# A change to a kernel

A Trainium2 kernel in raw Bass. Each change is traced through the code before it is run; then its result is given, and at the end why.

## The inputs

From the reference program:

~~~python
D_MODEL = 1024
BATCH = 1
SEQ = 1024
DEPTH = 1
DEC_BATCH = 1
DEC_SEQ = 32
PAST_LEN = 256
CHUNK = 64
QBLK = 128
H_A = 4
HD_A = 64
W_A = H_A * HD_A
H_I = 4
D_I = 32
TOPK_MAX = 256
H_B = 4
DK_B = 48
DV_B = 96
W_B = H_B * DV_B
GATE_RANK = 16
GLA_TAU = 16.0
H_C = 4
HD_C = 96
W_C = H_C * HD_C
CONV_W = 4
D_MIX = W_A + W_B + W_C
N_EXPERTS = 16
N_GROUPS = 4
EXPERTS_PER_GROUP = N_EXPERTS // N_GROUPS
TOP_K_EXPERTS = 2
D_EXPERT = 256
ALPHA = float((2 * DEPTH) ** 0.25)
BETA = float((8 * DEPTH) ** -0.25)
LN_EPS = 1e-5
_IN_SIZES = (W_A, W_A, W_A, H_I * D_I, D_I, H_I, H_B * DK_B, H_B * DK_B, W_B, W_B, GATE_RANK, W_C, W_C, W_C)
P_IN = sum(_IN_SIZES)
_IN_SPLITS = tuple(int(s) for s in np.cumsum(_IN_SIZES)[:-1])
F32 = jnp.float32
kernel_name = 'hybrid_dsa_gla_mlstm_moe_stream_step'
~~~

The reference program's inputs, by name, type and shape:

~~~text
x_prompt: float32 [1, 1024, 1024]
x_sample: float32 [1, 32, 1024]
cache_k: float32 [1, 1, 256, 4, 64]
cache_v: float32 [1, 1, 256, 4, 64]
cache_kidx: float32 [1, 1, 256, 32]
state_gla: float32 [1, 1, 4, 48, 96]
state_mlstm_C: float32 [1, 1, 4, 96, 96]
state_mlstm_n: float32 [1, 1, 4, 96]
state_mlstm_m: float32 [1, 1, 4]
state_conv: float32 [1, 1, 3, 384]
ln0_g: float32 [1024]
ln0_b: float32 [1024]
w_in: float32 [1, 1024, 3252]
w_gla_a2: float32 [1, 16, 192]
b_gla_a: float32 [1, 192]
g_gla: float32 [1, 384]
conv_w: float32 [1, 4, 384]
conv_b: float32 [1, 384]
w_mq: float32 [1, 4, 96, 96]
w_mk: float32 [1, 4, 96, 96]
w_if: float32 [1, 1152, 8]
b_if: float32 [1, 8]
g_mlstm: float32 [1, 384]
w_out: float32 [1, 1024, 1024]
ln1_g: float32 [1, 1024]
ln1_b: float32 [1, 1024]
w_router: float32 [1024, 16]
b_router: float32 [16]
w_exp_gate: float32 [1, 16, 1024, 256]
w_exp_up: float32 [1, 16, 1024, 256]
w_exp_down: float32 [1, 16, 256, 1024]
ln2_g: float32 [1, 1024]
ln2_b: float32 [1, 1024]
~~~

## The kernel

This version passes the check below. Parts that the changes do not touch are left out, as marked.

~~~python
import concourse.bass as bass
from concourse import mybir
from contextlib import ExitStack
import math
F32 = mybir.dt.float32
U32 = mybir.dt.uint32
I32 = mybir.dt.int32
U16 = mybir.dt.uint16
ALU = mybir.AluOpType
ACT = mybir.ActivationFunctionType
AX = mybir.AxisListType
D = 1024
KD = D // 128
SEQ, SMP, PAST = 1024, 32, 256
NPT = SEQ // 128
NT = NPT + 1
CHUNK = 64
H = 4
HA, WA = 64, 256
DI = 32
TOPK_P = min(256, SEQ // 4)
TOPK_S = min(256, (PAST + SMP) // 4)
DK, DV, WB = 48, 96, 384
RANK, TAU = 16, 16.0
HC, WC, CW = 96, 384, 4
P_IN = 3 * WA + H * DI + DI + H + 2 * H * DK + 2 * WB + RANK + 3 * WC
NE, NG, EPG, FF = 16, 4, 4, 256
ALPHA = 2.0 ** 0.25
EPS = 1e-5
CAP = 160
TOKENS = SEQ + SMP
MORE = -(-(TOKENS - CAP) // 128)
SLOTS = CAP + 128 * MORE
CB = CAP - 128
QB = 128 // CB
HALF = CAP // 2
DQ = D // QB
NW = 4
SPARE = 128
NEG = -1.0e30
BITS_FROM = 512
IG = 32
GR = IG + H
OUTSIDE = -3.0e38
CUTS = [0, 512, 932, 1316, 1700, 2100, 2484, 2868, P_IN]
NCUT = len(CUTS) - 1
WCUT = max(b - a for a, b in zip(CUTS, CUTS[1:]))
QS = 128 // SMP
def quarters(j):
    w = CUTS[j + 1] - CUTS[j]
    return [0, 128, 256, 384, w] if j == 1 else [w * q // QS for q in range(QS + 1)]
def tokens(t):
    return 128 if t < NPT else SMP
def keys(t):
    return 128 * (t + 1) if t < NPT else PAST + SMP
def selects(t):
    return keys(t) > (TOPK_P if t < NPT else TOPK_S)
def by_bits(t):
    return t < NPT and keys(t) >= BITS_FROM
def score_units(t):
    if not selects(t):
        return []
    return [(h, a, min(512, keys(t) - a)) for a in range(0, keys(t), 512) for h in range(H)]
def units_before(t):
    return sum(len(score_units(u)) for u in range(t))
def key_blocks(t):
    return -(-keys(t) // 128)
def block_groups(t):
    return [(b, min(4, key_blocks(t) - b)) for b in range(0, key_blocks(t), 4)]
def groups_before(t):
    return sum(len(block_groups(u)) for u in range(t)) * H
def semaphores(nc, ctx):
    sems = {}
    def S(name):
        if name not in sems:
            sems[name] = nc.alloc_semaphore(name)
        return sems[name]
    def give_back():
        nc.clear_and_free_semaphores(list(sems.values()))
        nc.all_engine_barrier()
    ctx.callback(give_back)
    return S
def build(nc, a, o):
    ctx = ExitStack()
    with ctx:
        x1_d = nc.dram_tensor("x1_rows", [TOKENS + SPARE, D], F32, kind="Internal").ap()
        acc_d = nc.dram_tensor("sum_rows", [TOKENS + SPARE, D], F32, kind="Internal").ap()
        slot_d = nc.dram_tensor("slot_tokens", [NE * SLOTS, 2], I32, kind="Internal").ap()
        em_d = nc.dram_tensor("expert_rows_more", [NE * 128 * MORE, D], F32, kind="Internal").ap()
        def keep(name, shape, dt=F32):
            return ctx.enter_context(nc.sbuf_tensor(name, shape, dt))
        ident = keep("ident", [128, 128])
        expert = keep("expert", [128, NT, 2])
        before = keep("before", [128, NT, 2])
        token_gate = keep("token_gate", [128, NT, 2, 2])
        ps = [ctx.enter_context(nc.psum_tensor(f"bank_pair{i}", [128, 1024], F32)) for i in range(4)]
        ones = keep("ones", [128, 1])
        chosen_sum = keep("chosen_sum", [128, NE])
        win = keep("win", [128, NWIN, KD // 2, WCUT])
        trunk(nc, a, o, win, ident, ones, chosen_sum, expert, before, token_gate, ps, x1_d, acc_d, slot_d)
        experts(nc, a, o, win, ident, ones, chosen_sum, expert, before, token_gate, ps, x1_d, acc_d, slot_d, em_d)
SLOTS_T = 18
ORDER = [0, 1, 7, 4, 5, 2, 3, 6]
def weave(strands, begins=None, slots=SLOTS_T):
    for s in range(slots):
        for strand, begin in zip(strands, begins or [0] * len(strands)):
            if s >= begin:
                next(strand, None)
    for strand in strands:
        assert next(strand, "over") == "over"
CUT_SLOT = [2 * c + 2 for c in range(NCUT)]
LN0_SLOT = 11
CHOOSE_SLOT = 2
PLACE_SLOT = 3
TURN_SLOT = [6, 8]
SCORE_SLOT = [10, 10, 12, 12, 14, 14, 16, 16]
ROUNDS = [0, 1, 1, 2, 2, 3, 2, 3, 2, 3, 2, 2, 4, 2, 2, 1, 0, 0]
NWIN = 3
FOLD_SLOT = 14
SAMPLE_BEGIN = 10
def attend_slots(t):
    return range(SLOTS_T) if t < NPT else [s for s in range(SLOTS_T) if s not in (8, 9)]
def logit_slot(t):
    return [0, 1, 4, 5] if t < NPT else [0, 0, 2, 2]
def prob_slot(t, h, v):
    return ([1, 3, 6, 7] if v == 0 else [4, 5, 8, 9])[h] if t < NPT else h + 1
def group_at(t, h, v):
    return groups_before(t) + 2 * (len(block_groups(t)) * (h // 2) + v) + h % 2
YA_SLOT = 6
def bank_uses(t):
    uses = [("x", 0), ("x", 1)]
    for s in range(1, SLOTS_T):
        if s in CUT_SLOT:
            uses.append(("cut", CUT_SLOT.index(s)))
        if s in TURN_SLOT:
            uses.append(("turn", TURN_SLOT.index(s)))
        uses += [("score", v) for v in range(len(score_units(t))) if SCORE_SLOT[v] == s]
    return uses
def use(t, what, which):
    return 2 + sum(len(bank_uses(u)) for u in range(t)) + bank_uses(t).index((what, which))
def trunk(nc, a, o, win, ident, ones, chosen_sum, expert, before, token_gate, ps, x1_d, acc_d, slot_d):
    ctx = ExitStack()
    S = semaphores(nc, ctx)
    x0_d = nc.dram_tensor("x0_rows", [TOKENS, D], F32, kind="Internal").ap()
    with ctx:
        def sb(name, shape, dt=F32):
            return ctx.enter_context(nc.sbuf_tensor(name, shape, dt))
        upper = sb("upper", [128, 128])
        picked = sb("picked", [128, 128])
        mid_p = sb("mid_p", [128, 128])
        mid_s = sb("mid_s", [SMP, SMP])
        half_p = sb("half_p", [128, 2])
        half_s = sb("half_s", [SMP, 2])
        minmask = sb("minmask", [128, 128])
        iota16 = sb("iota16", [128, NE])
        group16 = sb("group16", [128, NE])
        tok_id = token_gate[:, :, :, 0].bitcast(I32)
        gatew = token_gate[:, :, :, 1]
        pexp = sb("pexp", [128, 4])
        w_out = sb("w_out", [128, KD, D])
# ... lines 161 to 209 left out
        idx8 = sb("idx8", [128, 8], U32)
        slots_i = sb("slots_i", [128, NT, 2], I32)
        small = sb("small", [128, 288])
        glrT = sb("glrT", [RANK + 1, 128])
        lg = sb("lg", [128, H, 64])
        gtmp = sb("gtmp", [128, 2, H * DK])
        dec = sb("dec", [128, 2, H * 64])
        ecol = sb("ecol", [128, 2, 2])
        qk = sb("qk", [128, 2, H, 64])
        qkT = sb("qkT", [128, 2 + H, 128])
        att = sb("att", [128, H, 128])
        gS = {g: sb(f"gS_{g}", [128, 2, DV]) for g in "ps"}
        gS2 = sb("gS2", [128, 2, DV])
        yb = sb("yb", [128, WB])
        eg, eo = sb("eg", [128, WB]), sb("eo", [128, WC])
        ccx = sb("ccx", [HC, H, CW - 1 + 128])
        xconv = att[0:HC]
        H_DVE = 3
        conv_tmp = yb[0:HC, 0:128 * (H - H_DVE)].rearrange("p (h n) -> p h n", n=128)
        uT = sb("uT", [HC, H, 128])
        qcT, kcT = sb("qcT", [HC, H, 128]), sb("kcT", [HC, H, 128])
        kc = sb("kc", [128, H, HC])
        decay = sb("decay", [HC, H])
        mw = sb("mw", [128, H, 128])
        mp = sb("mp", [128, H, 128])
        cS = {g: sb(f"cS_{g}", [HC, H, HC + 1]) for g in "ps"}
        m0 = {g: sb(f"m0_{g}", [H, 1]) for g in "ps"}
        wif = mw[0:HC, 0, 0:24 * H].rearrange("p (b g) -> p b g", g=2 * H)
        row_f, row_ln, row_i, row_m = [mw[0:H, r, :] for r in range(H)]
        row_c, row_w = [mp[0:H, r, :] for r in range(2)]
        scv = small[0:HC, 100:100 + H * (CW - 1)].rearrange("p (h j) -> p h j", h=H)
        Z = [ps[0][:, 0:512], ps[0][:, 512:1024]]
        RA, RB = ps[1][:, 0:512], ps[1][:, 512:1024]
        SC = ps[2]
        logit_bank = lambda t, h: SC if t < NPT else Z[h % 2]
        route_bank = lambda t: MA if t < NPT - 1 else Z[0]
        TA, MA = ps[3][:, 0:512], ps[3][:, 512:1024]
        bc = lambda v: v.partition_broadcast(128)
        cache_loads = [(cach[:, :, 0:WA], a["cache_k"][0, 0].rearrange("(b p) h d -> p b (h d)", p=128))]
        cache_loads += [(cach[:, :, WA + DI * h:WA + DI * h + DI], a["cache_kidx"][0, 0].rearrange("(b p) d -> p b d", p=128)) for h in range(H)]
        vec_loads = [
            (a2b[0:RANK, :], a["w_gla_a2"][0]), (a2b[RANK:RANK + 1, :], a["b_gla_a"]),
            (ggla[:], bc(a["g_gla"][0])), (gml[:], bc(a["g_mlstm"][0])),
            (br[:], bc(a["b_router"])),
            (vc[:], a["cache_v"][0, 0].rearrange("(b p) h d -> p b (h d)", p=128)),
            (ln1g[:], bc(a["ln1_g"][0])), (ln1b[:], bc(a["ln1_b"][0])),
        ]
        vec_loads += [(cw[:, h, :], a["conv_w"][0][:, HC * h:HC * h + HC].rearrange("j d -> d j")) for h in range(H)]
        late_loads = []
        late_loads += [(wgv[HC:HC + 1, 0, 0:H], a["b_if"][:, H:2 * H]), (wgv[HC:HC + 1, 0, IG:GR], a["b_if"][:, 0:H])]
        late_loads += [(wr[:, :, 0:NE], a["w_router"].rearrange("(k p) e -> p k e", p=128))]
        N_VEC = len(vec_loads) + len(late_loads)
        fold_loads = [(wmq[:], a["w_mq"][0].rearrange("h d e -> d h e")), (wmk[:], a["w_mk"][0].rearrange("h d e -> d h e")),
                      (wif[:], a["w_if"][0].rearrange("(b d) g -> d b g", d=HC))]
        N_STATE = 1 + H + 2 + H
        grp = lambda t: "p" if t < NPT else "s"
        STAT0, MV0, RSTD0, NB0 = 0, 12, 14, 15
        STAT1, MV1, RSTD1, NB1 = 16, 28, 30, 31
        AMAX, ANEG, ASUM, AINV = 32, 36, 40, 44
        GMS, GRSTD = 52, 56
        DEN, EM, REC, MMS, MRSTD = 80, 84, 88, 92, 96
        RS, RSEL, RPAIR, RGS, RTOP, RF = 112, 128, 144, 168, 176, 184
        RIN, RSELM, RO, RSUM, RSCR = 192, 208, 224, 256, 272
        sm = lambda n, i, w=1: small[0:n, i:i + w]
        h4 = lambda bank, p, n: bank[0:p, :].rearrange("p (h n) -> p h n", h=H)[:, :, 0:n]
        zbank = lambda i: Z[i % 2]
        def tile_strands(f_attend, f_route, f_recur, f_project, f_select, f_fold):
            weave([f_project(0), f_fold()])
            for t in range(NT - 1):
                weave([strand(u) for strand, u in ((f_attend, t - 1), (f_route, t - 2), (f_recur, t), (f_project, t + 1),
                                                   (f_select, t)) if 0 <= u < NT])
            t = NPT
            weave([f_attend(t - 1), f_route(t - 2), f_recur(t), f_select(t), f_route(t - 1), f_attend(t), f_route(t)],
                  [0, 0, 0, 0, SLOTS_T, SAMPLE_BEGIN, SAMPLE_BEGIN + len(attend_slots(t))],
                  SAMPLE_BEGIN + len(attend_slots(t)) + SLOTS_T)
        def nothing(t=0):
            return iter(())
        block = ctx.enter_context(nc.Block())
        @block.sync
        def _(sp):
            def load_x(t):
                n = tokens(t)
                if t >= 2:
                    sp.wait_ge(S(f"x0_stored{t % 2}"), 16 * (t // 2))
                    sp.wait_ge(S("p_ps"), use(t - 2, "x", 1) + 1)
                src = a["x_prompt"][0, 128 * t:128 * t + n] if t < NPT else a["x_sample"][0]
                sp.dma_start(x0[0:n, t % 2, :], src).then_inc(S(f"x_loaded{t % 2}"), 16)
            def project(t):
# ... lines 298 to 302 left out
                for s in range(SLOTS_T):
                    if half < 2 * NCUT:
# ... lines 305 to 315 left out
                        half += 1
                    if t == 0 and s == 1:
                        with nc.allow_non_contiguous_dma("small vectors"):
                            for dst, src in fold_loads:
# ... lines 320 to 324 left out
                    if s == 2:
                        sp.wait_ge(S("x0_ready"), t + 1)
                        sp.dma_start(x0_d[128 * t:128 * t + n], x0[0:n, t % 2, :]).then_inc(S(f"x0_stored{t % 2}"), 16)
                    if s == 16 and t == 0:
                        sp.wait_ge(S("consts"), 1)
                        with nc.allow_non_contiguous_dma("small vectors"):
                            for dst, src in late_loads:
                                sp.dma_start(dst, src).then_inc(S("vec_loaded"), 16)
                    if s == 8:
# ... lines 334 to 336 left out
                        sp.dma_start(iout[0, 0, r0:r0 + n], zix[0:n, H * DI:H * DI + DI]).then_inc(S("kv_stored"), 16)
                    if s == 15 and t >= NPT - 1:
                        sp.wait_ge(S("p_copied"), use(t, "cut", ORDER.index(5)) + 1)
                        sp.dma_start(cout[0, 0], zc[n - 3:n, :]).then_inc(S("conv_stored"), 16)
                    if s == 4 and t + 2 < NT:
                        load_x(t + 2)
                    yield
            def attend(t):
                n = tokens(t)
                for s in range(SLOTS_T):
                    if s == 10:
                        sp.wait_ge(S("pT_ps"), groups_before(t + 1))
                        if t + 2 >= NT:
                            sp.wait_ge(S(f"x0_stored{t % 2}"), 16 * (t // 2 + 1))
                        if t == NPT:
                            sp.wait_ge(S("x1_stored"), 16 * t)
                            sp.wait_ge(S("x1T_ps"), 2 * t)
                        sp.dma_start(x1[0:n], x0_d[128 * t:128 * t + n]).then_inc(S("x0_back"), 16)
                    yield
# ... lines 356 to 385 left out
        def _(pool):
            G = nc.gpsimd
            n_step = [0]
            def step(ins):
                n_step[0] += 1
                ins.then_inc(S("pool_step"), 1)
                pool.wait_ge(S("pool_step"), n_step[0])
            def keep_where(out, base, pattern, mult, fill, op=ALU.is_ge):
                return G.affine_select(out=out, in_=out, compare_op=op, fill=fill, base=base,
                                       pattern=pattern, channel_multiplier=mult)
# ... lines 396 to 405 left out
            def norm_scale(n, mv, rstd, nb, out_sem):
                step(G.tensor_tensor(sm(n, rstd), sm(n, mv + 1), pexp[0:n, 0:1], ALU.pow))
                G.tensor_scalar(sm(n, nb), sm(n, mv), sm(n, rstd), -1.0, ALU.mult, ALU.mult).then_inc(S(out_sem), 1)
            def ln0(t):
                n = tokens(t)
                xt = x0[0:n, t % 2, :]
                pool.wait_ge(S("ln0_stats"), t + 1)
                norm_scale(n, MV0, RSTD0, NB0, "ln0_scale")
                pool.wait_ge(S("x_normed"), t + 1)
                if t == 0:
                    pool.wait_ge(S("ln0_loaded"), 32)
                step(G.tensor_tensor(xt, xt, ln0g[0:n], ALU.mult))
                G.tensor_tensor(xt, xt, ln0b[0:n], ALU.add).then_inc(S("x0_ready"), 1)
# ... lines 419 to 540 left out
            def project(t):
                n = tokens(t)
                units = score_units(t)
                for s in range(SLOTS_T):
                    if s == 0 and t == 0:
                        ln0(0)
                        constants()
                    for v in range(len(units)):
                        if SCORE_SLOT[v] == s:
# ... lines 550 to 553 left out
                            if h == 0:
                                pool.wait_ge(S("lm_ready"), H * (t - 1))
                            ins = G.tensor_scalar(r if h else sc, r, zw[0:n, t % 2, h:h + 1], None, ALU.mult)
                            if h:
# ... lines 558 to 560 left out
                            pool.wait_ge(S("rel_used"), u + 1)
                    if s == LN0_SLOT and t + 1 < NT:
                        ln0(t + 1)
                    yield
# ... lines 565 to 569 left out
        def _(act):
            A = nc.scalar
            n_step = [0]
            def step(ins):
                n_step[0] += 1
                ins.then_inc(S("act_step"), 1)
                act.wait_ge(S("act_step"), n_step[0])
# ... lines 577 to 581 left out
            def evacuate(i, copies):
                act.wait_ge(S("p_ps"), i + 1)
                for out, in_ in copies:
                    last = copy(out, in_)
                last.then_inc(S("p_copied"), 1)
            def ln0(t):
                xt = x0[0:tokens(t), t % 2, :]
                act.wait_ge(S("ln0_scale"), t + 1)
                A.activation(xt, xt, ACT.Identity, bias=sm(tokens(t), NB0), scale=sm(tokens(t), RSTD0)).then_inc(S("x_normed"), 1)
            def cut(t, c):
                n, j, i = tokens(t), ORDER[c], use(t, "cut", c)
                w = CUTS[j + 1] - CUTS[j]
                zp = zbank(i)[0:n, 0:w]
                if t == 0 and c == 0:
                    act.wait_ge(S("consts"), 1)
                if t:
# ... lines 598 to 633 left out
            def project(t):
# ... lines 635 to 637 left out
                for s in range(SLOTS_T):
# ... lines 639 to 660 left out
                    for v in range(len(units)):
                        if SCORE_SLOT[v] == s:
# ... lines 663 to 667 left out
                            A.activation(rel[0:n, u % 2, 0:w], zbank(i)[0:n, 0:w], ACT.Relu, scale=DI ** -0.5).then_inc(S("p_copied"), 1)
                    if s == LN0_SLOT and t + 1 < NT:
                        ln0(t + 1)
                    yield
# ... lines 672 to 685 left out
            def attend(t):
                n, K = tokens(t), keys(t)
                gb, groups = groups_before(t), block_groups(t)
                def spread(h, v):
# ... lines 690 to 701 left out
                for s in attend_slots(t):
                    for h in [h for h in range(H) if logit_slot(t)[h] == s]:
                        act.wait_ge(S("lm_ready"), H * t + h + 1)
                        A.activation(probs(t, h)[0:n, 0:K], probs(t, h)[0:n, 0:K], ACT.Exp, bias=sm(n, ANEG + h), scale=HA ** -0.5,
                                     accum_out=sm(n, ASUM + h)).then_inc(S("probs_ready"), 1)
                    if s < 10:
                        for h, v in [(h, v) for h in range(H) for v in range(len(groups)) if prob_slot(t, h, v) == s]:
                            spread(h, v)
                    if t == NPT and s == YA_SLOT:
                        act.wait_ge(S("pv_done"), groups_before(t + 1) // 2)
                        copy(yaS[:], h4(MA, 128, n)[:, 0:2]).then_inc(S("ya_saved"), 1)
                    for g in (0, 1) if s == 10 else ():
                        act.wait_ge(S("yT_ps"), 2 * t + g + 1)
                        if t:
                            act.wait_ge(S("parts_ps"), 4 * t)
                        k0 = 2 if g == 0 and t == NPT else 0
                        copy(yT[:, 4 * g + k0:4 * g + 4, 0:n], h4((MA, TA)[g], 128, n)[:, k0:4]).then_inc(S("yT_ready"), 1)
                    if s == 13:
# ... lines 720 to 725 left out
            def route(t):
                n = tokens(t)
                for s in range(SLOTS_T):
                    if s == 0:
                        act.wait_ge(S("parts_ps"), 4 * (t + 1))
                        copy(picked[:, 0:n], route_bank(t)[:, 0:n]).then_inc(S("parts_ready"), 1)
                    if s == 1:
                        act.wait_ge(S("route_ps"), t + 1)
                        A.activation(sm(n, RS, NE), route_bank(t)[0:n, 128:128 + NE], ACT.Exp, scale=-1.0).then_inc(S("route_exp"), 1)
                    yield
# ... lines 736 to 805 left out
        def _(dve):
            V = nc.vector
            n_step = [0]
            def step(ins):
                n_step[0] += 1
                ins.then_inc(S("dve_step"), 1)
                dve.wait_ge(S("dve_step"), n_step[0])
            def tell(ins, name, value):
                ins.then_inc(S(name), 1)
                dve.wait_ge(S(name), value)
            TT, TS, STT = V.tensor_tensor, V.tensor_scalar, V.scalar_tensor_tensor
            def stats(src, n, stat, mv, out_sem):
                V.bn_stats(sm(n, stat, 6), src[:, 0:512])
                step(V.bn_stats(sm(n, stat + 6, 6), src[:, 512:1024]))
                step(V.bn_aggr(sm(n, mv, 2), sm(n, stat, 12).rearrange("p (a b) -> p a b", a=2)))
                TS(sm(n, mv + 1), sm(n, mv + 1), EPS, None, ALU.add).then_inc(S(out_sem), 1)
            def ln0(t):
                if t == 0:
                    dve.wait_ge(S("ident_ready"), 1)
                dve.wait_ge(S(f"x_loaded{t % 2}"), 16 * (t // 2 + 1))
                if t:
                    dve.wait_ge(S("x_normed"), t)
                stats(x0[0:tokens(t), t % 2, :], tokens(t), STAT0, MV0, "ln0_stats")
            def project(t):
                for s in range(SLOTS_T):
                    if s == 0 and t == 0:
                        ln0(0)
                    if s == LN0_SLOT - 1 and t + 1 < NT:
                        ln0(t + 1)
                    yield
            def bits_begin(n, K, sc):
                count, sign2, sign, want = [found[0:n, i:i + 1] for i in range(1, 5)]
                V.memset(least[0:n], 2.0)
                step(TS(mark[0:n, 0:K], sc, 0.0, None, ALU.is_ge, ALU.add, accum_out=count))
                step(TS(sign2, count, float(TOPK_P), 2.0, ALU.is_ge, ALU.mult))
                TS(sign, sign2, -1.0, None, ALU.add)
                step(TS(want, sign2, (2 * TOPK_P - K - 1) / 2, float(K - TOPK_P + 1), ALU.mult, ALU.add))
                step(TS(sc, sc, sign, None, ALU.mult))
            def bits_next(n, K, sc, i):
                count, accept, want = found[0:n, 1:2], found[0:n, 5:6], found[0:n, 4:5]
                part, weight = (least_hi[0:n], 1 << (14 - i)) if i < 15 else (least_lo[0:n], 1 << (30 - i))
                step(TS(mark[0:n, 0:K], sc, least[0:n], None, ALU.is_ge, ALU.add, accum_out=count))
                step(TS(accept, count, want, float(weight), ALU.is_ge, ALU.mult))
                if i == 14:
                    V.memset(least_lo[0:n], 1 << 15)
                step(STT(out=part, in0=accept, scalar=-max(weight / 2, 1.0), in1=part, op0=ALU.add, op1=ALU.add))
            def bits_end(n, K, sc):
                count, sign, edge = found[0:n, 1:2], found[0:n, 3:4], found[0:n, 6:7]
                m = mark[0:n, 0:K]
                TS(edge, least[0:n], sign, None, ALU.mult)
                step(TS(sc, sc, sign, None, ALU.mult))
                step(TS(m, sc, edge, None, ALU.is_gt, ALU.add, accum_out=count))
                step(TS(m, sc, edge, None, ALU.is_equal))
                step(V.tensor_tensor_scan(m, m, m, count, ALU.add, ALU.max))
                step(TS(m, m, float(TOPK_P), None, ALU.is_gt))
                step(STT(out=m, in0=sc, scalar=edge, in1=m, op0=ALU.is_ge, op1=ALU.is_gt))
                step(STT(out=sc, in0=sc, scalar=edge, in1=m, op0=ALU.is_gt, op1=ALU.max))
                step(TS(sc, sc, -1.0, -NEG, ALU.add, ALU.mult))
            def select(t):
                n, K = tokens(t), keys(t)
                sc = score[0:n, t % 2, 0:K]
                if t < NPT:
                    corner = score[0:CHUNK, t % 2, K - CHUNK:K]
                rounds = 31 if by_bits(t) else (TOPK_P if t < NPT else TOPK_S) // 8 if selects(t) else 0
                for s in range(SLOTS_T):
                    if s == 0:
                        if t == 0:
                            dve.wait_ge(S("slots_cleared"), 48)
                        if selects(t):
                            dve.wait_ge(S("rel_used"), units_before(t + 1))
                        if t < NPT and not selects(t):
                            step(V.memset(sc, 0.0))
                        if t < NPT:
# ... lines 879 to 882 left out
                    for i in range(rounds * sum(share[:s]) // sum(share), rounds * sum(share[:s + 1]) // sum(share)):
                        if by_bits(t):
                            bits_next(n, K, sc, i)
                        else:
                            step(V.max(top8[0:n], sc))
                            step(V.match_replace(sc, top8[0:n], sc, NEG))
                    if s == SLOTS_T - 1 and by_bits(t):
                        bits_end(n, K, sc)
                    elif s == (SLOTS_T if t < NPT else SAMPLE_BEGIN) - 1 and selects(t):
                        step(TS(sc, sc, NEG, NEG, ALU.not_equal, ALU.mult))
                    yield
            def attend(t):
                n, K = tokens(t), keys(t)
                ng = len(block_groups(t))
                for s in attend_slots(t):
# ... lines 898 to 901 left out
                    for h in [h for h in range(H) if logit_slot(t)[h] == s]:
                        dve.wait_ge(S("logits_ps"), H * t + h + 1)
                        if 0 < t < NPT and h == 0:
                            dve.wait_ge(S("x1_stored"), 16 * t)
                            dve.wait_ge(S("x1T_ps"), 2 * t)
                        if h == 1 and 0 < t < NPT:
                            dve.wait_ge(S("route_ps"), t)
                        if h >= 2:
                            dve.wait_ge(S("pT_ps"), group_at(t, h - 2, ng - 1) + 1)
                        if t == 0 and h == 0:
                            dve.wait_ge(S("p_ps"), 2)
                        step(V.tensor_tensor_reduce(probs(t, h)[0:n, 0:K], logit_bank(t, h)[0:n, 0:K], score[0:n, t % 2, 0:K], 1.0, -3.0e38,
                                                    ALU.add, ALU.max, sm(n, AMAX + h)))
                        TS(sm(n, ANEG + h), sm(n, AMAX + h), -HA ** -0.5, None, ALU.mult).then_inc(S("lm_ready"), 1)
                    if s == 13:
                        dve.wait_ge(S("x0_back"), 16 * (t + 1))
                        for q in range(QS) if t == NPT else ():
                            dve.wait_ge(S("wo_ps"), 2 * t + 2)
                            cs = slice(D // QS * q, D // QS * (q + 1))
                            tell(STT(out=x1[0:n, cs], in0=x1[0:n, cs], scalar=ALPHA, in1=SC[SMP * q:SMP * q + SMP, 0:D // QS],
                                     op0=ALU.mult, op1=ALU.add), "residual_done", 2 * t + q + 1)
                        for c in range(2) if t < NPT else ():
                            dve.wait_ge(S("wo_ps"), 2 * t + c + 1)
                            cs = slice(512 * c, 512 * c + 512)
                            tell(STT(out=x1[0:n, cs], in0=x1[0:n, cs], scalar=ALPHA, in1=SC[0:n, cs],
                                     op0=ALU.mult, op1=ALU.add), "residual_done", 2 * t + c + 1)
                        stats(x1[0:n], n, STAT1, MV1, "ln1_stats")
# ... lines 929 to 933 left out
            def route(t):
                for s in range(SLOTS_T):
                    if s == CHOOSE_SLOT:
                        choose(t)
                    if s == PLACE_SLOT:
                        place(t)
                    yield
# ... lines 941 to 975 left out
            def place(t):
                n = tokens(t)
                dve.wait_ge(S("pos_ps"), t + 1)
                for k in range(2):
                    step(V.tensor_tensor_reduce(sm(n, RSCR, NE), RB[0:n, 0:NE], sm(n, RO + NE * k, NE), 1.0, -1.0,
                                                ALU.mult, ALU.add, before[0:n, t, k:k + 1]))
                step(STT(out=sm(n, RF + 6, 2), in0=expert[0:n, t, :], scalar=float(SLOTS), in1=before[0:n, t, :], op0=ALU.mult, op1=ALU.add))
                step(V.tensor_copy(slots_i[0:n, t, :], sm(n, RF + 6, 2)))
                TT(chosen_sum[0:n], chosen_sum[0:n], sm(n, RSUM, NE), ALU.add).then_inc(S("slots_ready"), 1)
            def recur(t):
# ... lines 986 to 989 left out
                for s in range(SLOTS_T):
                    if s == 0 and t == 0:
                        dve.wait_ge(S("consts"), 1)
                        dve.wait_ge(S("vec_loaded"), 16 * N_VEC)
# ... lines 994 to 1094 left out
        def _(pe):
            E = nc.tensor
            mmul = E.matmul
            n_step = [0]
            def step(ins):
                n_step[0] += 1
                ins.then_inc(S("pe_step"), 1)
                pe.wait_ge(S("pe_step"), n_step[0])
            tr = lambda out, in_: E.transpose(out, in_, ident[0:in_.shape[0], 0:in_.shape[0]])
            def four(src, n, g):
                bank = (TA, MA)[g]
                for k in range(4):
                    last = tr(bank[:, 128 * k:128 * k + n], src[:, 512 * g + 128 * k:512 * g + 128 * k + 128])
                return last
            def bank(i):
                if i >= 2:
                    pe.wait_ge(S("p_copied"), i - 1)
                return zbank(i)
# ... lines 1113 to 1166 left out
                            zb = bank(use(t, "score", v))
                            if v == 0:
                                pe.wait_ge(S("p_copied"), use(t, "turn", 1) + 1)
                            mmul(zb[0:n, 0:w], qiT[DI * h:DI * h + DI, 0:n], ki[DI * h:DI * h + DI, k0:k0 + w],
                                 start=True, stop=True).then_inc(S("p_ps"), 1)
                    yield
            def fold_gates():
                for s in range(SLOTS_T):
                    if s == FOLD_SLOT:
                        pe.wait_ge(S("fold_loaded"), 48)
                        for h in range(H):
                            tr(RA[0:HC, 128 * h:128 * h + HC], wmq[:, h, :])
                        for h in range(H):
                            last = tr(RB[0:HC, 128 * h:128 * h + HC], wmk[:, h, :])
                        last.then_inc(S("wT_ps"), 1)
                    if s == FOLD_SLOT + 1:
                        pe.wait_ge(S("wT_ready"), 1)
                        for h in range(H):
                            g8 = RA[0:HC, 2 * H * h:2 * H * h + 2 * H]
                            mmul(g8, qcT[:, h, 0:HC], wif[:, h, :], start=True, stop=False)
                            last = mmul(g8, kcT[:, h, 0:HC], wif[:, H + h, :], start=False, stop=True)
                        last.then_inc(S("wg_ps"), 1)
                    yield
            def attend(t):
                n, K = tokens(t), keys(t)
                kt = kT if t < NPT else kTs
                gb, groups = groups_before(t), block_groups(t)
                def logits(h):
                    if t == NPT:
                        if h < 2:
                            pe.wait_ge(S("p_copied"), 2 + sum(len(bank_uses(u)) for u in range(NT)))
                        else:
                            pe.wait_ge(S("lm_ready"), H * t + h - 1)
                    else:
                        if t or h:
                            pe.wait_ge(S("lm_ready"), H * t + h)
                        if t and h == 0:
                            pe.wait_ge(S("residual_done"), 2 * t)
                    b = HA * (h % 2)
                    for c in range(0, K, 512):
                        w = min(512, K - c)
                        last = mmul(logit_bank(t, h)[0:n, c:c + w], qT[b:b + HA, t % 2, h // 2, 0:n], kt[b:b + HA, h // 2, c:c + w], start=True, stop=True)
                    last.then_inc(S("logits_ps"), 1)
                def turn(h, v):
                    b0, nb = groups[v]
                    g = group_at(t, h, v)
                    if v == 0:
                        pe.wait_ge(S("over_ready"), H * t + h + 1)
                    if g:
                        pe.wait_ge(S("pT_ready"), g)
                    if g == gb and t:
                        pe.wait_ge(S("x1T_ready" if t < NPT else "yT_ready"), 2 * t)
                    for b in range(b0, b0 + nb):
                        kb = min(128, K - 128 * b)
                        last = mmul(TA[0:kb, 128 * (b - b0):128 * (b - b0) + n], probs(t, h)[0:n, 128 * b:128 * b + kb], over_sum(n, h),
                                    start=True, stop=True)
                    last.then_inc(S("pT_ps"), 1)
                def values(p, v):
                    b0, nb = groups[v]
                    g = group_at(t, 2 * p, v)
                    pe.wait_ge(S("pT_ready"), g + 2)
                    if g == gb and t == NPT:
                        pe.wait_ge(S("yT_ready"), 2 * t)
                    elif g == gb and t:
                        pe.wait_ge(S("route_exp"), t)
                    for b in range(b0, b0 + nb):
                        kb = min(128, K - 128 * b)
                        vv = va[0:kb, b, :] if t < NPT else (vc[0:kb, b, :] if b < 2 else va[0:kb, t, :])
                        for h in (2 * p, 2 * p + 1):
                            r = HA * (h % 2)
                            last = mmul(MA[r:r + HA, 128 * p:128 * p + n], vv[:, HA * h:HA * h + HA], pT[0:kb, h % 2, b - b0, 0:n],
                                        start=(b == 0), stop=(128 * b + kb == K))
                    last.then_inc(S("pv_done"), 1)
                for s in attend_slots(t):
                    for h in range(1, H):
                        if s and logit_slot(t)[h] == s:
                            logits(h)
                    if s < 11:
                        for p in range(2):
                            for v in range(len(groups)):
                                if prob_slot(t, 2 * p + 1, v) + 1 == s:
                                    values(p, v)
                        for h in range(H):
                            for v in range(len(groups)):
                                if prob_slot(t, h, v) == s:
                                    turn(h, v)
                    for h in range(H):
                        if s == 0 and logit_slot(t)[h] == 0:
                            logits(h)
                    if s == 10:
                        pe.wait_ge(S("yb_ready"), t + 1)
                        pe.wait_ge(S("yc_ready"), t + 1)
                        pe.wait_ge(S("pT_ready"), groups_before(t + 1))
                        if t == NPT:
                            pe.wait_ge(S("x1T_ready"), 2 * t)
                        for k in range(2, KD):
                            last = tr((MA, TA)[k // 4][:, 128 * (k % 4):128 * (k % 4) + n], y[0:n, 128 * k:128 * k + 128])
                            if k % 4 == 3:
                                last.then_inc(S("yT_ps"), 1)
                    if s in (12, 13):
                        c = s - 12
                        yk = lambda k: yaS[:, k, :] if t == NPT and k < 2 else yT[:, k, 0:n]
                        if c == 0:
                            if t == 0:
                                pe.wait_ge(S("w_out_loaded"), 16)
                            pe.wait_ge(S("yT_ready"), 2 * t + 2)
                            pe.wait_ge(S("lm_ready"), H * (t + 1))
                            if t == NPT:
                                pe.wait_ge(S("residual_done"), 2 * t)
                        if t < NPT:
                            for k in range(KD):
                                last = mmul(SC[0:n, 512 * c:512 * c + 512], yk(k), w_out[:, k, 512 * c:512 * c + 512],
                                            start=(k == 0), stop=(k == KD - 1))
                            last.then_inc(S("wo_ps"), 1)
                        elif c:
                            for k in range(KD):
                                for q in range(QS):
                                    last = mmul(SC[SMP * q:SMP * q + SMP, 0:D // QS], yk(k),
                                                w_out[:, k, D // QS * q:D // QS * (q + 1)], start=(k == 0), stop=(k == KD - 1))
                                    if k == KD - 1 and q >= QS - 2:
                                        last.then_inc(S("wo_ps"), 1)
                    if s == 17:
# ... lines 1289 to 1295 left out
            def route(t):
                n = tokens(t)
                for s in range(SLOTS_T):
                    if s == 0:
# ... lines 1300 to 1302 left out
                        elif t == NPT - 1:
                            pe.wait_ge(S("lm_ready"), H * NT)
                        for k in range(KD):
                            last = mmul(route_bank(t)[32 * (k % 4):32 * (k % 4) + 32, 0:n], wr[:, k, :], yT[:, k, 0:n], start=(k < 4), stop=(k >= 4))
# ... lines 1307 to 1320 left out
            def recur(t):
# ... lines 1322 to 1326 left out
                for s in range(SLOTS_T):
# ... lines 1328 to 1396 left out
                    if s == 9:
# ... lines 1398 to 1404 left out
                        for h in range(H):
                            if n < 128 and h:
                                step(last)
                            last = mmul(RA[0:n, DV * h:DV * h + DV], att[0:n, h, 0:n], zvt[:, DV * h:DV * h + DV], start=True, stop=False)
# ... lines 1409 to 1443 left out
def first_weights(win):
    flat = [win[:, i].rearrange("p k n -> p (k n)") for i in range(3)]
    return [flat[0].rearrange("p (k f) -> p k f", k=KD), flat[1].rearrange("p (k f) -> p k f", k=KD),
            flat[2].rearrange("p (k d) -> p k d", k=FF // 128)]
def experts(nc, a, o, win, ident, ones, chosen_sum, expert, before, token_gate, ps, x1_d, acc_d, slot_d, em_d):
    ctx = ExitStack()
    S = semaphores(nc, ctx)
    with ctx:
        more_i = ctx.enter_context(nc.sbuf_tensor("more_i", [128, NT, 2], I32))
        w_more = ctx.enter_context(nc.sbuf_tensor("w_more", [128, NT, 2], F32))
        xr = ctx.enter_context(nc.sbuf_tensor("xr", [128, NT, D], F32))
        g2 = ctx.enter_context(nc.sbuf_tensor("g2", [128, D], F32))
        b2 = ctx.enter_context(nc.sbuf_tensor("b2", [128, D], F32))
        mlps(nc, S, a, win, ident, ones, chosen_sum, expert, before, token_gate, more_i, w_more, xr, g2, b2, ps, x1_d, acc_d, slot_d, em_d)
        finish_rows(nc, S, o, xr, g2, b2)
def mlps(nc, S, a, win, ident, ones, chosen_sum, expert, before, token_gate, more_i, w_more, xr, g2, b2, ps, x1_d, acc_d, slot_d, em_d):
    ctx = ExitStack()
    with ctx:
        def sb(name, shape, dt=F32):
            return ctx.enter_context(nc.sbuf_tensor(name, shape, dt))
        first = first_weights(win)
        wg = [first[0]] + [sb(f"wg{j}", [128, KD, FF])[:] for j in range(1, NW)]
        wu = [first[1]] + [sb(f"wu{j}", [128, KD, FF])[:] for j in range(1, NW)]
        wd = [first[2]] + [sb(f"wd{j}", [128, FF // 128, D])[:] for j in range(1, NW)]
        id_a = sb("id_a", [128, NE, 2], I32)
        id_b = sb("id_b", [128, NE, 2], I32)
# ... lines 1470 to 1485 left out
        T = [ps[1][:, 0:512], ps[1][:, 512:1024]]
        GU = [ps[0][:, 0:512], ps[0][:, 512:1024]]
        OA, OB = ps[2], ps[3]
# ... lines 1489 to 1493 left out
        with nc.Block() as block:
            @block.sync
            def _(sp):
                def load(e):
                    j = e % NW
                    for w, src in ((wg, "gate"), (wu, "up"), (wd, "down")):
                        sp.dma_start(w[j], wsrc[src][:, e]).then_inc(S(f"w_loaded{j}"), 16)
# ... lines 1501 to 1521 left out
                def gather(e):
                    for b in range(2):
                        pool.indirect_dma_start(
                            out=xg[e % 2][0:HALF, b, :], out_offset=None, in_=x1_d,
                            in_offset=bass.IndirectOffsetOnAxis(ap=id_h[b][:, e, 0:1], axis=0)).then_inc(S(f"xg_loaded{e % 2}"), 16)
                def add_rows(e):
                    if e:
                        pool.wait_ge(S("added_a"), 16 * e)
                        pool.wait_ge(S("added_b"), 16 * e)
                    pool.wait_ge(S("oa_copied"), e + 1)
                    pool.indirect_dma_start(
                        out=acc_d, out_offset=bass.IndirectOffsetOnAxis(ap=id_a[:, e, 0:1], axis=0),
                        in_=rows_a[e % 2][:], in_offset=None, compute_op=ALU.add).then_inc(S("added_a"), 16)
                    pool.wait_ge(S("ob_copied"), e + 1)
                    pool.indirect_dma_start(
                        out=acc_q, out_offset=bass.IndirectOffsetOnAxis(ap=at_b[:, e:e + 1], axis=0),
                        in_=rows_b[e % 2][:], in_offset=None, compute_op=ALU.add).then_inc(S("added_b"), 16)
# ... lines 1539 to 1558 left out
            def _(act):
                A = nc.scalar
                def turned(e):
                    for u in range(4):
                        act.wait_ge(S("xgT_ps"), 4 * e + u + 1)
                        A.activation(xgT[:, e % 2, 2 * u:2 * u + 2, :], T[u % 2][:, 0:2 * CAP].rearrange("p (k n) -> p k n", k=2),
                                     ACT.Copy).then_inc(S("xgT_copied"), 1)
# ... lines 1566 to 1583 left out
            def _(dve):
                V = nc.vector
# ... lines 1586 to 1590 left out
                def step(ins):
                    n_step[0] += 1
                    ins.then_inc(S("place_step"), 1)
                    dve.wait_ge(S("place_step"), n_step[0])
# ... lines 1595 to 1606 left out
                for e in range(NE):
                    for f in range(2):
                        dve.wait_ge(S("gate_ready"), 2 * e + f + 1)
                        if e and f == 0:
                            dve.wait_ge(S("ob_ps"), e)
                        V.tensor_tensor(hT[:, f, :], gate[:, f, :], GU[f][:, CAP:2 * CAP], ALU.mult).then_inc(S("h_ready"), 1)
# ... lines 1613 to 1617 left out
            def _(pe):
                E = nc.tensor
                E.matmul(OB[:, 0:NE], ones[:].to_broadcast([128, 128]), chosen_sum[:], start=True, stop=True).then_inc(S("counts_ps"), 1)
                pe.wait_ge(S("most_ready"), 2)
                def turn(e):
                    pe.wait_ge(S(f"xg_loaded{e % 2}"), 32 * (e // 2 + 1))
                    for u in range(4):
                        if 4 * e + u >= 2:
                            pe.wait_ge(S("xgT_copied"), 4 * e + u - 1)
                        for k in (2 * u, 2 * u + 1):
                            for b in range(2):
                                c = CAP * (k % 2) + HALF * b
                                last = E.transpose(T[u % 2][:, c:c + HALF], xg[e % 2][0:HALF, b, 128 * k:128 * k + 128], ident[0:HALF, 0:HALF])
                        last.then_inc(S("xgT_ps"), 1)
# ... lines 1632 to 1664 left out
        with nc.Block() as block:
            F = lambda name: S("more_" + name)
# ... lines 1667 to 1704 left out
            def _(act):
                A = nc.scalar
                n_most = act.value_load(most_i[0:1, 0:1])
                with act.If(n_most > CAP):
                    with act.Fori(0, NE * MORE) as q:
                        for u in range(2):
                            act.wait_ge(F("xgT_ps"), q * 2 + (u + 1))
                            A.activation(xgT[:, 0, 4 * u:4 * u + 4, 0:128], T[u].rearrange("p (k n) -> p k n", k=4), ACT.Copy).then_inc(F("xgT_copied"), 1)
                        act.wait_ge(F("gu_ps"), q + 1)
                        for f in range(2):
                            A.activation(hT[:, f, 0:128], GU[f][:, 0:128], ACT.Silu).then_inc(F("gate_ready"), 1)
            @block.vector
            def _(dve):
                V = nc.vector
# ... lines 1719 to 1739 left out
            def _(pe):
                E = nc.tensor
# ... lines 1742 to 1768 left out
def finish_rows(nc, S, o, xr, g2, b2):
    ctx = ExitStack()
    with ctx:
        def sb(name, shape, dt=F32):
            return ctx.enter_context(nc.sbuf_tensor(name, shape, dt))
# ... lines 1774 to 1777 left out
        TOTAL, NMU, SS, VAR, RSTD = [lambda t, i=i: st[0:tokens(t), t, i:i + 1] for i in range(5)]
        block = ctx.enter_context(nc.Block())
        @block.sync
        def _(sp):
            for t in range(NT):
                n = tokens(t)
                sp.wait_ge(S("y_ready"), t + 1)
                dst = o["y_p"][0, 128 * t:128 * t + n] if t < NPT else o["y_s"][0]
                sp.dma_start(dst, y2[0:n, t, :]).then_inc(S("y_stored"), 16)
            sp.wait_ge(S("y_stored"), 16 * NT)
        @block.gpsimd
        def _(pool):
            G = nc.gpsimd
            G.memset(half[:], -0.5).then_inc(S("half_set"), 1)
            pool.wait_ge(S("half_set"), 1)
            for t in range(NT):
                pool.wait_ge(S("ss_ready"), t + 1)
                G.tensor_scalar(VAR(t), SS(t), 1.0 / D, EPS / ALPHA ** 2, ALU.mult, ALU.add).then_inc(S("var_ready"), 1)
                pool.wait_ge(S("var_ready"), t + 1)
                G.tensor_tensor(RSTD(t), VAR(t), half[0:tokens(t)], ALU.pow).then_inc(S("rstd_ready"), 1)
        @block.scalar
        def _(act):
            A = nc.scalar
            def total(t):
                act.wait_ge(S(f"xr_loaded{t}"), 16)
                if t >= 2:
                    act.wait_ge(S("ss_ready"), t - 1)
                A.activation(squares[0:tokens(t), t % 2, :], xr[0:tokens(t), t, :], ACT.Copy, accum_out=TOTAL(t)).then_inc(S("total_ready"), 1)
# ... lines 1806 to 1815 left out
        def _(dve):
            V = nc.vector
# ... lines 1818 to 1831 left out
        def _(pe):
            pass
INS = ['x_prompt', 'x_sample', 'cache_k', 'cache_v', 'cache_kidx', 'state_gla', 'state_mlstm_C', 'state_mlstm_n',
# ... lines 1835 to 1837 left out
def _group(g, b, s):
    return [(f"k_{g}", (1, b, s, H, HA)), (f"v_{g}", (1, b, s, H, HA)), (f"kidx_{g}", (1, b, s, DI)),
            (f"gla_{g}", (1, b, H, DK, DV)), (f"mC_{g}", (1, b, H, HC, HC)), (f"mn_{g}", (1, b, H, HC)),
            (f"mm_{g}", (1, b, H)), (f"conv_{g}", (1, b, CW - 1, WC))]
OUTS = [("y_p", (1, SEQ, D)), ("y_s", (1, SMP, D))] + _group("p", 1, SEQ) + _group("s", 1, SMP)
def kernel(**inputs):
# ... lines 1844 to 1848 left out
    for name in INS:
        arr = np.ascontiguousarray(inputs[name])
        arrays[f"in_{name}"] = arr
        ins[name] = nc.dram_tensor(f"in_{name}", arr.shape, mybir.dt.from_np(arr.dtype), kind="ExternalInput").ap()
    for name, shape in OUTS:
        outs[name] = nc.dram_tensor(f"out_{name}", shape, F32, kind="ExternalOutput").ap()
# ... lines 1855 to 1858 left out
~~~

## The check

Each version is built for the chip and then run in the instruction-level simulator with its race detector on. The run must end, and the outputs must be finite and agree with the reference within bounds. A version can fail by a data race, a semaphore race, a deadlock, NaN or inf, wrong values, a read of memory that it has not written, or a refusal by the build. The simulator fills memory that was never written with NaN and refuses most reads of bytes that still belong to an earlier tile.

## Change 1, to the kernel above

~~~diff
--- before.py
+++ after.py
@@ -53,6 +53,8 @@
     return 128 if t < NPT else SMP
 def keys(t):
     return 128 * (t + 1) if t < NPT else PAST + SMP
+def by_pairs(t):
+    return t < NPT and keys(t) <= 512
 def selects(t):
     return keys(t) > (TOPK_P if t < NPT else TOPK_S)
 def by_bits(t):
@@ -121,9 +123,9 @@
 def attend_slots(t):
     return range(SLOTS_T) if t < NPT else [s for s in range(SLOTS_T) if s not in (8, 9)]
 def logit_slot(t):
-    return [0, 1, 4, 5] if t < NPT else [0, 0, 2, 2]
+    return [0, 0, 2, 2] if t == NPT else [1, 1, 4, 4] if by_pairs(t) else [0, 1, 4, 5]
 def prob_slot(t, h, v):
-    return ([1, 3, 6, 7] if v == 0 else [4, 5, 8, 9])[h] if t < NPT else h + 1
+    return ([2, 3, 6, 7] if by_pairs(t) else [1, 3, 6, 7] if v == 0 else [4, 5, 8, 9])[h] if t < NPT else h + 1
 def group_at(t, h, v):
     return groups_before(t) + 2 * (len(block_groups(t)) * (h // 2) + v) + h % 2
 YA_SLOT = 6
@@ -241,7 +243,7 @@
         Z = [ps[0][:, 0:512], ps[0][:, 512:1024]]
         RA, RB = ps[1][:, 0:512], ps[1][:, 512:1024]
         SC = ps[2]
-        logit_bank = lambda t, h: SC if t < NPT else Z[h % 2]
+        logit_bank = lambda t, h: Z[h % 2] if t == NPT else SC[:, 512 * (h % 2):] if by_pairs(t) else SC
         route_bank = lambda t: MA if t < NPT - 1 else Z[0]
         TA, MA = ps[3][:, 0:512], ps[3][:, 512:1024]
         bc = lambda v: v.partition_broadcast(128)
@@ -1198,8 +1200,9 @@
                         else:
                             pe.wait_ge(S("lm_ready"), H * t + h - 1)
                     else:
-                        if t or h:
-                            pe.wait_ge(S("lm_ready"), H * t + h)
+                        first = h - h % 2 if by_pairs(t) else h
+                        if t or first:
+                            pe.wait_ge(S("lm_ready"), H * t + first)
                         if t and h == 0:
                             pe.wait_ge(S("residual_done"), 2 * t)
                     b = HA * (h % 2)
@@ -1238,7 +1241,7 @@
                                         start=(b == 0), stop=(128 * b + kb == K))
                     last.then_inc(S("pv_done"), 1)
                 for s in attend_slots(t):
-                    for h in range(1, H):
+                    for h in range(H):
                         if s and logit_slot(t)[h] == s:
                             logits(h)
                     if s < 11:
~~~

### Trace

1. Hunks in order.
 - `by_pairs(t)`: new predicate, true for t = 0..3 (keys 128, 256, 384, 512).
 - `logit_slot`: [1,1,4,4] for paired tiles instead of [0,1,4,5]; [0,0,2,2] for t = 8 and [0,1,4,5] for t = 4..7 stay.
 - `prob_slot`: [2,3,6,7] for paired tiles instead of [1,3,6,7].
 - `logit_bank`: odd heads of paired tiles go to the second bank of `ps[2]`.
 - PE `logits`: the `lm_ready` wait becomes 4t + `first`, with `first` = 0,0,2,2 over the heads of paired tiles.
 - PE loop: `range(H)` so that h = 0 is issued when its slot is nonzero.

2. Conditional parsing. `([2, 3, 6, 7] if by_pairs(t) else [1, 3, 6, 7] if v == 0 else [4, 5, 8, 9])[h] if t < NPT else h + 1` groups to the right. Paired tiles have at most 4 key blocks, so `block_groups` has one entry and v is only 0; dropping the v test loses nothing. For t = 8, `by_pairs` is False through `t < NPT`.

3. Is every head issued once on PE? t = 2: slot 1 issues logits(0), logits(1) by the first loop; slot 4 issues 2 and 3; the last loop needs `s == 0 and logit_slot(t)[h] == 0`, never true. t = 5: slot 0 issues h = 0 by the last loop; the first has `if s`. t = 8: heads 0, 1 by the last loop, 2, 3 at slot 2. Each head gives one `logits_ps`, in head order, so counts 4t+h+1 hold.

4. Shapes. `SC[:, 512 * (h % 2):]` is [128,1024] for even heads, [128,512] for odd. At t = 3, K = 512: one chunk, c = 0, w = 512, exactly one 2 KiB bank, columns 0..511 or 512..1023. DVE reads `logit_bank(t, h)[0:n, 0:K]` through the same lambda, and this remains its only PSUM input beside `score` in SBUF. Legal.

5. Bank reuse, t = 2. PE: logits(0) waits `lm_ready` 8 and `residual_done` 4, logits(1) waits `lm_ready` 8; then logits(2) and (3) wait 10. DVE raises `lm_ready` to 9 after reducing head 0 and to 10 after head 1; the reduce is inside `step`, so it has completed before the TS that increments. Value 10 thus means both banks were read. At t = 0, heads 0, 1 wait for nothing and heads 2, 3 for 2. DVE reading bank 0 while PE writes bank 1 is a different bank; the Trainium skill on PSUM lets that run clean.

6. Do heads 0 and 1 collide inside PE? `b = HA * (h % 2)` places their operands at partitions 0..63 and 64..127, different row tiles, with no wait between them now. The Trainium skill warns that different row tiles may not write one bank at the same time. Head 0 writes the first bank of `ps[2]`, head 1 the second, so they may overlap. Heads 2 and 3 repeat this pairing. `start=True` clears bits only in its own bank.

7. Other printed users of SC. `wo` at slots 12, 13 waits `lm_ready` 4(t+1), hence all four reduces. Next tile's logits(0) waits `residual_done` 2t; does logits(1), writing columns 512..1023, need it too? PE passes it in program order just before, at logits(0). At the handover to t = 4, logits(0) waits 16 and 8 and writes 640 columns over both banks; covered.

8. `probs` lifetimes. The accessor is left out, but DVE keeps its guards: h = 0 waits `x1_stored` 16t and `x1T_ps` 2t, h = 1 waits `route_ps` t, h >= 2 waits `group_at(t, h - 2, 0) + 1` = gb + h - 1, the turn of head h-2. Turns 0 and 1 are at slots 2 and 3, so slot 4 reduces of heads 2 and 3 wait for earlier PE work.

9. Deadlock, t = 2, slot by slot.
 - Slot 1: PE logits 0, 1, then the later strands, route(1) among them. DVE reduces 0, then waits `route_ps` 2 for head 1; that head already sat at slot 1 with this wait. ACT's head-1 exponential precedes its `route_exp` in slot 1 as before, and `parts_ready` comes from its slot 0.
 - Slot 2: turn(0) wants `over_ready` 9; its producer is left out, but head 0's probabilities come from slot 1.
 - Slot 3: turn(1).
 - Slot 4: PE logits 2, 3 need `lm_ready` 10, from DVE slot 1; then values(0) (3 + 1) needs `pT_ready` g+2, from spreads at slots 2 and 3, and `route_exp` 2 from slot 1.
 - Slots 6, 7, 8: turn(2), turn(3), values(1).
 No back-pointing wait appears.

10. Which waits now come later? On PE, `residual_done` 2t and `lm_ready` 4t used to precede the other strands of slot 0. Both are implied: `wo` of attend(t-1) waited `lm_ready` 4t at slot 12. As for `residual_done`, the x1 transposes come at slot 17, whose lines are left out, while layer-norm statistics of x1 follow the residual on DVE. Route(t-1) reads `yT` and writes MA, not SC.

11. On DVE and ACT, slot 0 of recur and select now precedes the head-0 reduce. Does select(t+1) need its wait? It writes `score[(t+1) % 2]`, last read by attend(t-1), earlier on DVE and followed by a wait. `mark` in `bits_begin` lives through all rounds while attend uses `probs` and `x1`, so it cannot share bytes with those. Slot 0 of recur on DVE, and ACT's recur and project, are left out; whether they leaned on the old wait cannot be settled.

12. `qT`. attend(t) reads parity t % 2 while project(t+2) in the same weave fills that parity again from turn slot 6. The last read moves from slot 5 to 4, and PE matmuls complete in program order, so the reads move further from the overwrite.

13. Pool's `pool.wait_ge(S("lm_ready"), H * (t - 1))` still sees four increments per tile in head order, all from DVE.

14. Weighing. No printed line yields a fault. The riskiest access is head 3 or 2 overwriting a bank still being read, closed by `pe.wait_ge(S("lm_ready"), H * t + first)` with `first` = 2; next, the unwaited pair of row tiles, closed by separate banks. The residual risk is hidden slot-0 work that relied on the earlier head-0 waits, which would show as a data race. The forecast is a pass.

Verdict before the run: it passes the check (chance of passing: 80 in 100).

### Result

The version passed the check. It also gave the right result on a Trainium2 chip.

## Why change 1 passed

A near version read memory that it had not written, or went out of bounds:

~~~text
RuntimeError: Attempt to read data for psum tensor bank_pair2 (id: 3) accessed memory that's uninitialized
~~~

From that version to this one:

~~~diff
--- before.py
+++ after.py
@@ -1242,5 +1242,5 @@
                     last.then_inc(S("pv_done"), 1)
                 for s in attend_slots(t):
-                    for h in range(1, H):
+                    for h in range(H):
                         if s and logit_slot(t)[h] == s:
                             logits(h)
~~~

The likeliest break was head 0. `logit_slot` now gives paired tiles `[1, 1, 4, 4]`, so head 0 leaves slot 0. The only other call that issues it needs `s == 0 and logit_slot(t)[h] == 0`. `for h in range(H)` keeps it right: slot 1 now issues `logits(0)` and then `logits(1)`.

The near version has `range(1, H)`. On tile 0 nothing issues `logits(0)`. `logits(1)` waits for no `lm_ready`, writes the second bank of `SC` and raises `logits_ps` to 1. DVE's wait for head 0, `H * t + h + 1` = 1, is met by that increment, and the reduce reads columns 0 to 127 of `SC`, which no printed line has written by then. The message names `bank_pair2`, which is `ps[2]`, that is `SC`. That tile 0 is the one met is likely, as the message names no instruction.

The double use of `SC` holds because heads 2 and 3 wait `lm_ready` at 4t + 2, raised only after both reduces finished. Heads 0 and 1, in different row tiles, write separate banks, as the PSUM page of the Trainium skill asks.

The deciding rule comes from the code: a semaphore count does not say which head raised it.

The trace in hindsight. Step 3 decided it: each head is issued once, by the first loop at slots 1 and 4, so the `logits_ps` counts match the heads; the near version's run shows what happens otherwise. Steps 5 and 6 close bank reuse and the row tiles; their numbers (8, 9, 10) recount. Steps 8 to 12 rest partly on left-out lines (`probs`, `over_ready`, `recur`, `x1T_ps`), and step 11 infers where `mark` lies. The passing simulator run settles step 11's open doubt about hidden slot-0 work for the checker; the chip run gave the right result.

To carry over. When a change moves an item to another slot of a schedule, check that every loop that issues it still covers its index there, because a counting semaphore may let the next item's increment stand in for the missing one.
